# A change to a kernel

A Trainium2 kernel in raw Bass. Each change is traced through the code before it is run; then its result is given, and at the end why.

## The inputs

From the reference program:

~~~python
D_MODEL = 1024
BATCH = 1
SEQ = 256
DEPTH = 2
CHUNK = 64
N_MIXERS = 3
ROPE_THETA = 500000.0
EPS = 1e-6
NEG = -1e30
SWA_HEADS = 16
SWA_KV_HEADS = 2
SWA_HEAD_DIM = 64
SWA_WINDOW = 128
SWA_WINDOW_CHUNKS = SWA_WINDOW // CHUNK
SWA_ROT_DIM = SWA_HEAD_DIM // 4
SWA_QKV_DIM = (SWA_HEADS + 2 * SWA_KV_HEADS) * SWA_HEAD_DIM
SSM_D_INNER = 2 * D_MODEL
SSM_HEAD_DIM = 64
SSM_HEADS = SSM_D_INNER // SSM_HEAD_DIM
SSM_GROUPS = 8
SSM_STATE = 128
SSM_CONV = 4
SSM_BLOCK = CHUNK
SSM_CONV_DIM = SSM_D_INNER + 2 * SSM_GROUPS * SSM_STATE
SSM_IN_DIM = SSM_D_INNER + SSM_CONV_DIM + SSM_HEADS
MLA_HEADS = 16
MLA_Q_RANK = 768
MLA_KV_RANK = 256
MLA_NOPE_DIM = 64
MLA_ROPE_DIM = 32
MLA_V_DIM = 64
MLA_Q_BLOCK = 128
MLA_DOWN_DIM = MLA_Q_RANK + MLA_KV_RANK + MLA_ROPE_DIM
D_FF = 3584
N_EXPERTS = 8
TOP_K = 2
kernel_name = 'hybrid_swa_ssd_mla_moe_trunk'
~~~

The reference program's inputs, by name, type and shape:

~~~text
x: float32 [1, 256, 1024]
positions: int32 [1, 256]
ln_mix: float32 [2, 1024]
ln_ffn: float32 [2, 1024]
ln_final: float32 [1024]
swa_w_qkv: float32 [1, 1024, 1280]
swa_b_qkv: float32 [1, 1280]
swa_sinks: float32 [1, 16]
swa_w_o: float32 [1, 1024, 1024]
ssm_w_in: float32 [1, 1024, 6176]
ssm_conv_w: float32 [1, 4, 4096]
ssm_conv_b: float32 [1, 4096]
ssm_dt_bias: float32 [1, 32]
ssm_a_log: float32 [1, 32]
ssm_d: float32 [1, 32]
ssm_norm: float32 [1, 2048]
ssm_w_out: float32 [1, 2048, 1024]
mla_w_down: float32 [0, 1024, 1056]
mla_q_norm: float32 [0, 768]
mla_kv_norm: float32 [0, 256]
mla_w_uq: float32 [0, 768, 1536]
mla_w_ukv: float32 [0, 256, 2048]
mla_w_o: float32 [0, 1024, 1024]
ffn_w_gu: float32 [1, 1024, 7168]
ffn_w_down: float32 [1, 3584, 1024]
moe_w_router: float32 [1, 1024, 8]
moe_w_gu: float32 [1, 8, 1024, 7168]
moe_w_down: float32 [1, 8, 3584, 1024]
~~~

## The kernel

This version passes the check below. Parts that the changes do not touch are left out, as marked.

~~~python
import math
from contextlib import ExitStack
import numpy as np
import concourse.bass as bass
from concourse import mybir
ALU = mybir.AluOpType
ACT = mybir.ActivationFunctionType
F32 = mybir.dt.float32
# ... lines 9 to 14 stand in the diff
D = 1024
KD = D // P
EPS = 1e-6
CH = 64
HEADS, KV, HD = 16, 2, 64
PAIRS = HEADS // 2
QKV = (HEADS + 2 * KV) * HD
# ... lines 22 to 32 left out
G, REP, N = 8, 4, 128
SH = G * REP
CONV = 4
CT = (DI + 2 * G * N) // P
E = 8
RING = 6
SPLIT = 3
# ... lines 40 to 43 left out
SLOT = 2048
LAYER_CHUNKS = 6 * NJ
def build(nc, x, positions, ln_mix, ln_ffn, ln_final, swa_w_qkv, swa_b_qkv, swa_sinks, swa_w_o,
# ... lines 47 to 52 left out
    def sem(name):
        return ctx.enter_context(nc.semaphore(name))
    with ctx:
# ... lines 56 to 59 left out
        B0, C0 = DI + DI, DI + DI + G * N
# ... lines 61 to 72 left out
        for g in range(G):
# ... lines 74 to 82 left out
        GR0, SO0, MOE0 = Z0 + 8, Z0 + 8 + 2 * G, Z0 + 8 + 2 * G + KI // 2
        assert len(stream) == MOE0 and MOE0 % RING == 0 and LAYER_CHUNKS % RING == 0
        def phase(**shapes):
            with ExitStack() as held:
                return [held.enter_context(nc.sbuf_tensor(name, [P, *s[0]], s[1], align_bytes=ALIGN))[:]
                        for name, s in shapes.items()]
        ring = sb("ring", [P, RING, SLOT])
# ... lines 90 to 95 stand in the diff
        lo_ready = sem("lo_ready")
        chunk_used = sem("chunk_used")
        def loads_until(n):
            return sum(16 * len(stream[m]) for m in range(n % RING, n + 1, RING))
        slot_base = [loads_until(MOE0 - RING + r) for r in range(RING)]
        def chunk(n, w, depth=SPLIT):
            return tuple(v[:, n % d, 0:SLOT // w * w].rearrange("p (k n) -> p k n", n=w)
                         for v, d in ((w_hi, depth), (w_lo, SPLIT)))
        h = sb("h", [P, TT, D])
        xs = sb("xs", [P, TT, D])
        ident = sb("ident", [P, P])
        tri = sb("tri", [P, P])
        tri_lt = sb("tri_lt", [P, P])
# ... lines 109 to 116 left out
        dtb = sb("dtb", [P, SH])
        alog = sb("alog", [P, SH])
        dsk = sb("dsk", [P, SH])
        dtw = sb("dtw", [P, KD, SH])
# ... lines 121 to 125 left out
        sm = sb("sm", [P, TT, 4, HEADS])
        dts = sb("dts", [P, 12, 2 * SH])
        rt = sb("rt", [P, 16, TT * E])
        acol = dts[:, 10:12].rearrange("p a b -> p (a b)")
        root_table = sb("root_table", [P, 8])
        masked = sb("masked", [P, 1])
        zeros = sb("zeros", [P, 512])
# ... lines 133 to 140 left out
        qkv, kd, qT, kT, vmid, prob, pT, oT_hi, bias_q1 = phase(
            qkv=((TT, QKV), F32), kd=((TT, KV, 2, HD), F32), qT=((PAIRS, T), F32), kT=((KV, T), F32),
            vmid=((KV * HD,), F32), prob=((TT, HEADS, P), F32), pT=((HEADS, P), F32),
            oT_hi=((PAIRS, T), F32R), bias_q1=((512,), F32))
        oT_lo, = phase(oT_lo=((PAIRS, T), F32R))
        bias_q0 = prob[:].rearrange("p a b c -> p (a b c)")[:, 0:512]
        bias_kv = prob[:].rearrange("p a b c -> p (a b c)")[:, 512:768]
        rtmp = pT[:].rearrange("p a b -> p (a b)")[:, 0:4 * TT * HEADS // 2 * NF]
        vecs = pT[:, 8]
        cwr = pT[:, 9]
        gains0 = pT[:, 10]
        S_BANKS = {(0, 0): (1, 2), (0, 1): (3, 0), (1, 0): (4, 5), (1, 1): (6, 7)}
        O_BANK = {(0, 0): 1, (0, 1): 3, (1, 0): 4, (1, 1): 6}
        f_hT_hi, f_hT_lo = phase(f_hT_hi=((KF, T), F32R), f_hT_lo=((KF, T), F32R))
        f_sg, f_hh = xs[:, 0].rearrange("p (t n) -> p t n", t=TT), xs[:, 1].rearrange("p (t n) -> p t n", t=TT)
        z, y, acc, Xdt, arg, M, CBm, sq_out, U = phase(
            z=((G, TT, 256), F32), y=((G, TT, 256), F32), acc=((4, T), F32),
            Xdt=((TT, REP * 64), F32), arg=((3, REP, P), F32), M=((3, REP, P), F32), CBm=((3, P), F32),
            sq_out=((TT, 256), F32), U=((4, T + 3), F32))
        XC = xs[:].rearrange("p t (a b) -> p (t a b)", b=T).rearrange("p (s a b) -> p s a b", s=2, b=T)
        yT_hi, yT_lo = phase(yT_hi=((KI, T), F32R), yT_lo=((KI, T), F32R))
        sq_sums = rt[:, 10].rearrange("p (t g) -> p t g", t=TT)
        m_sg, m_hh, m_hT_hi, m_hT_lo, xgT_hi, xgT_lo, xg, yg, gain_row, cmp8 = phase(
# ... lines 164 to 169 stand in the diff
        sel_first, logits_T = m_sg[:, 0, 0:T].rearrange("p (t s) -> p t s", t=TT), m_sg[0:E, 1, 0:T]
        sel_last = cmp8[:].rearrange("p a t j -> p (a t j)").rearrange("p (t s) -> p t s", t=TT)
        sel_last_T = zeros[:, 0:T].rearrange("p (t s) -> p t s", t=TT)
        def of_part(t, q, part):
            return sm[:, t, q].rearrange("p (a x i) -> p x a i", a=2, x=2)[:, part]
        def inv_of(q):
            return st[:, q, 6:8]
# ... lines 177 to 182 left out
        x0_loaded, x1_loaded, ident_ready, gains0_loaded, gains0_T = map(
            sem, ("x0_loaded", "x1_loaded", "ident_ready", "gains0_loaded", "gains0_T"))
        gains0_sb, inv_ready = sem("gains0_sb"), sem("inv_ready")
        pos_loaded, vec_loaded, bc_loaded, bias_loaded, dtw_loaded = map(
            sem, ("pos_loaded", "vec_loaded", "bc_loaded", "bias_loaded", "dtw_loaded"))
        const_ready, vec_T, vec_sb = map(sem, ("const_ready", "vec_T", "vec_sb"))
        sq_done, var_done, sqrt_done, xs_done, xT_mm, hT_done, h_done = map(
            sem, ("sq_done", "var_done", "sqrt_done", "xs_done", "xT_mm", "hT_done", "h_done"))
        angle_done, trig_done, qkv_mm, qkv_sb, rope_done, qkT_mm, qkT_sb, s_mm, sm_sub, sm_exp = map(
            sem, ("angle_done", "trig_done", "qkv_mm", "qkv_sb", "rope_done", "qkT_mm", "qkT_sb", "s_mm",
                  "sm_sub", "sm_exp"))
        p_ready, pT_mm, pT_sb, o_mm, o_sb, wo_mm = map(
            sem, ("p_ready", "pT_mm", "pT_sb", "o_mm", "o_sb", "wo_mm"))
        fd_first, hn_done, hn_hi, hn_lo, inv_mm = map(sem, ("fd_first", "hn_done", "hn_hi", "hn_lo", "inv_mm"))
        f_gate, f_up, f_silu, f_h, f_T, f_Tsb = map(
# ... lines 198 to 205 stand in the diff
        r_logit, r_max, r_exp, r_sel, r_cnt, r_passes, r_slots = map(
            sem, ("r_logit", "r_max", "r_exp", "r_sel", "r_cnt", "r_passes", "r_slots"))
        rwg_ready, column_ready, so_first, raw_T, r_mm, r_sb, sel_ready, first_mm, first_hi = map(
            sem, ("rwg_ready", "column_ready", "so_first", "raw_T", "r_mm", "r_sb", "sel_ready", "first_mm", "first_hi"))
        last_ready, last_T, last_sb, y_left, y_right, back_mm, h_final, sq_final, y_added = map(
            sem, ("last_ready", "last_T", "last_sb", "y_left", "y_right", "back_mm", "h_final", "sq_final",
                  "y_added"))
        rows_ready, rows_sent, xg_loaded, xg_T, xg_hi, xg_lo = map(
            sem, ("rows_ready", "rows_sent", "xg_loaded", "xg_T", "xg_hi", "xg_lo"))
        m_silu, m_h, m_T, m_This, m_Tsb, m_y, m_ysb, y_stored, y_got_in = map(
            sem, ("m_silu", "m_h", "m_T", "m_This", "m_Tsb", "m_y", "m_ysb", "y_stored", "y_got_in"))
        y_free, zeros_ready, rows_cleared = map(sem, ("y_free", "zeros_ready", "rows_cleared"))
        out_ready, out_stored = map(sem, ("out_ready", "out_stored"))
        ffn_gain_loaded, gain_loaded = map(sem, ("ffn_gain_loaded", "gain_loaded"))
        hT_his, hT_los, o_los, f_This, c_yThi = map(sem, ("hT_his", "hT_los", "o_los", "f_This", "c_yThi"))
        block = ctx.enter_context(nc.Block())
        @block.sync
        def _(sp):
# ... lines 224 to 256 left out
        def _(pool_e):
            pool_e.memset(ident[:], 0.0)
            pool_e.drain()
            pool_e.affine_select(out=ident[:], in_=ident[:], compare_op=ALU.not_equal, fill=1.0, base=0,
                                 pattern=[[-1, P]], channel_multiplier=1).then_inc(ident_ready, 1)
            pool_e.memset(zeros[:], 0.0).then_inc(zeros_ready, 1)
            pool_e.memset(masked[:], -1e30)
            pool_e.memset(tri[:], 1.0)
            pool_e.memset(tri_lt[:], 1.0)
            pool_e.memset(ones[:], 1.0)
            pool_e.memset(jlt[:], 1.0)
            for i in range(NF):
                pool_e.memset(invf[:, i:i + 1], float(np.float32(THETA ** (-2.0 * i / ROT))))
# ... lines 270 to 272 left out
            pool_e.affine_select(out=tri[:], in_=tri[:], compare_op=ALU.is_ge, fill=0.0, base=0,
                                 pattern=[[1, P]], channel_multiplier=-1)
            pool_e.affine_select(out=tri_lt[:], in_=tri_lt[:], compare_op=ALU.is_ge, fill=0.0, base=-1,
# ... lines 276 to 286 left out
            pool_e.dma_start(dtw[:], block_of(ssm_w_in[0], 0, KD, C0 + G * N, SH)).then_inc(dtw_loaded, 16)
# ... lines 288 to 291 left out
            for i in range(2 * E + 2):
                for a in range(2):
                    pool_e.dma_start(xg_rows[i][:, 512 * a:512 * (a + 1)], zeros[:]).then_inc(rows_cleared, 16)
            for i in range(E - 1, 2 * E):
                for a in range(2):
                    pool_e.dma_start(y_rows[i][:, 512 * a:512 * (a + 1)], zeros[:]).then_inc(rows_cleared, 16)
            pool_e.wait_ge(rows_cleared, 2 * (3 * E + 3) * 16)
# ... lines 299 to 319 left out
        def _(act):
# ... lines 321 to 340 left out
            def ahead(n):
                while split[0] <= min(n, MOE0 - 1):
                    m = split[0]
                    act.wait_ge(slot_loaded[m % RING], loads_until(m))
                    if m >= SPLIT:
                        act.wait_ge(chunk_used, m - SPLIT + 1)
                    w = sum(p[3] * p[1] for p in stream[m])
                    act.activation(w_hi[:, m % SPLIT, 0:w], ring[:, m % RING, 0:w], ACT.Copy).then_inc(hi_ready, 1)
# ... lines 349 to 354 left out
            def norm_hi(q, pieces=range(4)):
                for i in pieces:
                    act.wait_ge(hT_done, 4 * q + i + 1)
                    part = (slice(None), slice((i % 2) * 4, (i % 2) * 4 + 4), slice((i // 2) * P, (i // 2 + 1) * P))
                    act.activation(hT_hi[part], hT[part], ACT.Copy).then_inc(hT_his, 1)
# ... lines 360 to 377 left out
            def heads_T(part):
                if part == 0:
                    act.wait_ge(qkT_mm, 1)
                    act.activation(kT.rearrange("p a (t n) -> p t a n", t=TT),
                                   bank[0][:].rearrange("p (t a n) -> p t a n", t=TT, a=KV), ACT.Copy).then_inc(qkT_sb, 1)
                for t in range(TT):
                    act.wait_ge(qkT_mm, 2 + 2 * part + t)
                    act.activation(qT[:, 4 * part:4 * part + 4, t * P:(t + 1) * P],
                                   bank[6 + t][:].rearrange("p (a b) -> p a b", b=P), ACT.Copy).then_inc(qkT_sb, 1)
            def exponentials(part, t):
                act.wait_ge(sm_sub, 2 * part + t + 1)
                act.activation(of_part(t, 2, part), of_part(t, 2, part), ACT.Exp)
                for p in range(2):
                    for i in range(4):
                        s = p * PAIRS + 4 * part + i
                        ins = act.activation(prob[:, t, s], bank[S_BANKS[part, t][p]][:, i * P:(i + 1) * P], ACT.Exp,
                                             scale=HD ** -0.5, bias=sm[:, t, 1, s:s + 1],
                                             accum_out=sm[:, t, 3, s:s + 1])
                ins.then_inc(sm_exp, 1)
            def weights_T(part, t):
                if part == 1:
                    act.wait_ge(o_mm, t + 1)
                for p in range(2):
                    act.wait_ge(pT_mm, 4 * part + 2 * t + p + 1)
                    s = p * PAIRS + 4 * t
                    act.activation(pT[:, s:s + 4, :], bank[S_BANKS[part, t][p]][:].rearrange("p (a b) -> p a b", b=P),
                                   ACT.Copy).then_inc(pT_sb, 1)
            def heads_out(part, t):
                act.wait_ge(o_mm, 2 * part + t + 1)
                act.activation(oT_hi[:, 4 * part:4 * part + 4, t * P:(t + 1) * P],
                               bank[O_BANK[part, t]][:].rearrange("p (a b) -> p a b", b=P), ACT.Copy).then_inc(o_sb, 1)
# ... lines 409 to 437 left out
            for j in range(NJ + 1):
                for b in range(TT):
                    if j < NJ:
# ... lines 441 to 444 left out
                        act.activation(f_sg[:, b], bank[b][:], ACT.Silu, scale=inv_of(1)[:, b:b + 1]).then_inc(f_silu, 1)
                    else:
                        ahead(FDN0 + 1)
                if j >= 1:
                    for b in range(TT):
                        act.wait_ge(f_T, 2 * (j - 1) + b + 1)
                        act.activation(f_hT_hi[:, 4 * (j - 1):4 * j, b * P:(b + 1) * P],
                                       bank[4 + b][:].rearrange("p (a b) -> p a b", b=P),
                                       ACT.Copy).then_inc(f_This, 1)
# ... lines 454 to 466 left out
            act.activation(dts[:, 5, 0:SH], alog[:], ACT.Exp).then_inc(c_ea, 1)
            act.wait_ge(c_nabs, 1)
            act.activation(dts[:, 2], dts[:, 1], ACT.Exp).then_inc(c_e, 1)
            act.wait_ge(c_u1, 1)
            act.activation(dts[:, 4], dts[:, 3], ACT.Ln).then_inc(c_ln, 1)
            for n in range(4):
                for t in range(TT):
                    i = 2 * n + t
                    ahead(Z0 + 2 * n + 3)
                    if n == 3:
                        act.wait_ge(hn_done, t + 1)
                        act.wait_ge(chunk_used, Z0 + 7 + t)
                        act.activation(hT_hi[:, 4 * t:4 * t + 4], hT[:, 4 * t:4 * t + 4], ACT.Copy).then_inc(hn_hi, 1)
                    act.wait_ge(*((c_z, n + 1), (chunk_used, Z0 + 2 * n + 2))[t])
                    act.activation(z[:, 2 * n:2 * n + 2, t], bank[i % 4][:].rearrange("p (g c) -> p g c", g=2),
                                   ACT.Silu, scale=inv_of(2)[:, t:t + 1]).then_inc(c_zs, 1)
            act.wait_ge(c_pad, 1)
            ahead(GR0 + 2)
            for s in range(G + 3):
                tiles = (2 * s, 2 * s + 1, KI + s, KI + G + s)
                if s < G:
                    for i in range(2):
                        act.wait_ge(*((c_proj, s + 1), (chunk_used, GR0 + 2 * s + 2))[i])
                        if s >= 1:
                            act.wait_ge(c_xc, 4 * s)
                        for a in (2 * i, 2 * i + 1):
                            act.activation(acc[:, a], bank[i][:, (a % 2) * T:(a % 2 + 1) * T], ACT.Copy,
                                           scale=cwT[:, CONV - 1, tiles[a]:tiles[a] + 1])
                        if s >= 1:
                            act.wait_ge(c_conv, s)
                        act.activation(U[:, 2 * i:2 * i + 2, 3:], bank[i][:].rearrange("p (a b) -> p a b", b=T),
                                       ACT.Copy).then_inc(c_u, 1)
                    ahead(GR0 + 2 * s + (3 if s < G - 1 else 4))
                    act.wait_ge(c_conv, s + 1)
                    if s >= 2:
                        act.wait_ge(c_cb, s - 1)
                    for i, ct in enumerate(tiles):
                        act.activation(XC[:, s % 2, i], acc[:, i], ACT.Silu,
                                       bias=vT[:, 48 + ct:49 + ct]).then_inc(c_xc, 1)
                if s >= G:
# ... lines 507 to 518 stand in the diff
                if g >= 0:
                    act.wait_ge(c_yT, g + 1)
                    for t in range(TT):
                        act.activation(sq_out[:, t], y[:, g, t], ACT.Square,
                                       accum_out=sq_sums[:, t, g:g + 1]).then_inc(c_sq, 1)
                    for k in range(2):
                        act.activation(yT_hi[:, 2 * g + k], bank[7][:, k * T:(k + 1) * T], ACT.Copy,
                                       scale=vT[:, 32 + 2 * g + k:33 + 2 * g + k]).then_inc(c_yThi, 1)
            ahead(MOE0 - 1)
            act.wait_ge(c_conv, G)
            act.wait_ge(c_sq, 2 * G)
# ... lines 530 to 532 left out
            def ahead_e(at, a, b, depth=HI):
                for c in range(a, b):
# ... lines 535 to 537 left out
                    act.activation(w_hi[:, c % HI], ring[:, c % RING], ACT.Copy).then_inc(hi_ready, 1)
            ahead_e(0, 0, 2, SPLIT)
            load_roots(3)
            for i in range(4):
                act.wait_ge(xT_mm, 12 + i + 1)
                part = (slice(None), slice((i % 2) * 4, (i % 2) * 4 + 4), slice((i // 2) * P, (i // 2 + 1) * P))
                act.activation(hT[part], bank[4 + i][:].rearrange("p (a b) -> p a b", b=P), ACT.Copy).then_inc(raw_T, 1)
            act.wait_ge(var_done, 4)
            act.activation(st[:, 3, 4:6], st[:, 3, 2:4], ACT.Sqrt).then_inc(sqrt_done, 1)
            act.activation(root_table[:, 5:6], ones[:, 5:6], ACT.Exp)
            act.wait_ge(r_mm, 1)
            act.activation(logits_T, bank[0][0:E, 0:T], ACT.Copy).then_inc(r_sb, 1)
            act.wait_ge(r_max, 1)
            act.activation(rt[:, 2], rt[:, 1], ACT.Exp).then_inc(r_exp, 1)
            for k in range(KD):
                act.wait_ge(first_mm, (1, 1, 2, 2, 3, 3, 4, 5)[k])
                act.activation(xgT_hi[:, k], first_rows[k], ACT.Copy,
                               scale=vT[:, 24 + k:25 + k]).then_inc(first_hi, 1)
            ahead_e(0, 2, SPLIT, SPLIT)
            ahead_e(0, SPLIT, LEAD)
            act.wait_ge(r_passes, 1)
            last = act.value_load(last_i[0:1, 0:1], min_val=E - 1, max_val=2 * E - 1)
            def rows_split(it):
                for i in range(2):
                    act.wait_ge(xg_T, it * 2 + (i + 1))
                    act.activation(xgT_hi[:, 4 * i:4 * i + 4], bank[i][:].rearrange("p (a b) -> p a b", b=P),
                                   ACT.Copy).then_inc(xg_hi, 1)
            act.sem_inc(m_ysb, 2)
            act.activation(root_table[:, 6:7], ones[:, 6:7], ACT.Silu)
            def expert(it, is_last):
                def m_hi(f):
                    act.wait_ge(m_T, it * NJ + (f + 1))
                    act.activation(m_hT_hi[:, 4 * f:4 * f + 4, :], bank[4 + f % 2][:].rearrange("p (a b) -> p a b", b=P),
                                   ACT.Copy).then_inc(m_This, 1)
# ... lines 572 to 588 left out
                if is_last:
                    act.wait_ge(last_T, 1)
                    act.activation(sel_last_T, bank[0][:, 0:T].rearrange("p (t s) -> p t s", t=TT), ACT.Copy
# ... lines 592 to 597 left out
                if is_last:
# ... lines 599 to 601 left out
                    act.activation(yg[:, 0:512], bank[6][:], ACT.Copy).then_inc(y_left, 1)
                    return
                ahead_e(it + 1, 0, LEAD)
                for i in range(2):
# ... lines 606 to 608 left out
                    act.activation(yg[:, 512 * i:512 * (i + 1)], bank[6 + i][:], ACT.Copy).then_inc(m_ysb, 1)
# ... lines 610 to 627 left out
        def _(pe):
# ... lines 629 to 639 left out
            pe.transpose(bank[0][:, 0:16], gains0[0:16, :], ident[0:16, 0:16]).then_inc(gains0_T, 1)
# ... lines 641 to 686 left out
            pe.transpose(bank[7][:, P:2 * P], cwr[:], ident[:]).then_inc(vec_T, 1)
# ... lines 688 to 798 left out
            def f_transposes(j):
                for b in range(TT):
# ... lines 801 to 803 left out
                    for a in range(4):
                        ins = pe.transpose(bank[4 + b][:, a * P:(a + 1) * P], f_hh[:, b, a * P:(a + 1) * P],
                                           ident[:])
# ... lines 807 to 846 left out
            for t in range(TT):
                for k in range(KD):
                    ins = pe.matmul(bank[6][:, t * SH:(t + 1) * SH], hT[:, k, t * P:(t + 1) * P], dtw[:, k, :],
                                    start=(k == 0), stop=(k == KD - 1))
            ins.then_inc(c_dt, 1)
            for n in range(1, 4):
                if n >= 2:
                    pe.wait_ge(c_zs, 2 * n - 2)
                if n == 2:
                    pe.wait_ge(inv_ready, 2)
                    for t in range(TT):
                        ins = pe.matmul(bank[5][:, t * P:(t + 1) * P], inv_of(2)[:, t:t + 1].to_broadcast([P, P]), ident[:],
                                        start=True, stop=True)
                    ins.then_inc(inv_mm, 1)
                times_1024(Z0 + 2 * n, hTs, [bank[(2 * n + t) % 4][:] for t in range(TT)], c_z)
            pe.wait_ge(c_dtA, 1)
            dtA = dts[:, 8].rearrange("p (t h) -> p t h", t=TT)
            pe.matmul(bank[7][:, 0:SH], tri[:], dtA[:, 0, :], start=True, stop=True)
# ... lines 865 to 870 stand in the diff
                    pe.wait_ge(c_yTsb, 2 * g)
                for k in range(2):
                    for t in range(TT):
                        ins = pe.transpose(bank[7][:, k * T + t * P:k * T + (t + 1) * P],
                                           y[:, g, t, k * P:(k + 1) * P], ident[:])
                ins.then_inc(c_yT, 1)
            def out_product(c, tiles=range(TT)):
                pe.wait_ge(c_yTsb, 2 * c + 2)
                return times_rows(SO0, (yT_hi, yT_lo), c, KI, tiles)
            for s in range(G + 2):
                if s < G:
                    if s >= 1:
                        pe.wait_ge(c_u, 2 * s)
                    for half in range(2):
# ... lines 885 to 888 left out
                        for i in range(4):
                            for k in range(4):
                                ins = product(bank[i // 2][:, (i % 2) * T:(i % 2 + 1) * T],
# ... lines 892 to 894 left out
                            if i == 3 or (i == 1 and half == 1):
                                ins.then_inc((c_proj, chunk_used)[i // 2], 1)
                if s == G:
                    pe.wait_ge(c_u, 2 * G)
# ... lines 899 to 903 left out
                if g >= 0:
                    pe.wait_ge(c_m, g + 1)
                    if g >= 1:
                        pe.wait_ge(c_yadd, g)
                    for r in range(REP):
                        xr = slice(r * 64, (r + 1) * 64)
                        pe.matmul(bank[6][:, r * 64:(r + 1) * 64], M[:, 0, r], Xdt[:, 0, xr],
                                  start=True, stop=True)
                        pe.matmul(bank[6][:, (REP + r) * 64:(REP + r + 1) * 64], M[:, 2, r], Xdt[:, 0, xr],
                                  start=True, stop=False)
                        ins = pe.matmul(bank[6][:, (REP + r) * 64:(REP + r + 1) * 64], M[:, 1, r],
                                        Xdt[:, 1, xr], start=False, stop=True)
                    ins.then_inc(c_y, 1)
                g = s - 1
                if 0 <= g < G:
                    if g >= 1:
# ... lines 920 to 930 stand in the diff
                        pe.wait_ge(c_xd, 2 * g)
                    for t in range(TT):
                        for i in range(2):
                            ins = pe.transpose(bank[2][:, t * T + i * P:t * T + (i + 1) * P],
                                               XC[:, g % 2, i, t * P:(t + 1) * P], ident[:])
                    ins.then_inc(c_xT, 1)
                    B_, C_ = XC[:, g % 2, 2], XC[:, g % 2, 3]
# ... lines 938 to 943 stand in the diff
                        out_product(c, (1,))
            for c in (3, 4):
                out_product(c)
            y_transposes(G - 1)
            out_product(5)
            out_product(6, (0,))
            out_product(7, (0,)).then_inc(so_first, 1)
            out_product(6, (1,))
            pe.wait_ge(h_done, 10)
# ... lines 953 to 965 left out
            for t in range(TT):
                ins = pe.transpose(bank[0][:, T + t * E:T + (t + 1) * E], logits_T[:, t * P:(t + 1) * P],
                                   ident[0:E, 0:E])
# ... lines 969 to 971 left out
            pe.matmul(bank[1][:, 0:E], tri_lt[:], chosen[:, 0, :], start=True, stop=True)
            pe.matmul(bank[1][:, E:2 * E], ones[:], chosen[:, 0, :], start=True, stop=False)
            pe.matmul(bank[1][:, E:2 * E], tri_lt[:], chosen[:, 1, :], start=False, stop=True).then_inc(r_cnt, 1)
# ... lines 975 to 985 left out
            def rows_transposed(it):
                pe.wait_ge(xg_loaded, it * 16 + 16)
                for k in range(KD):
                    ins = pe.transpose(bank[k // 4][:, (k % 4) * P:(k % 4 + 1) * P], xg[:, k * P:(k + 1) * P], ident[:])
                    if k % 4 == 3:
                        ins.then_inc(xg_T, 1)
            def expert(it, is_last):
                def have_e(c):
                    pe.wait_ge(lo_ready, it * LAYER_CHUNKS + (MOE0 + c + 1))
                def m_transposes(f):
# ... lines 996 to 998 left out
                    for a in range(4):
                        ins = pe.transpose(bank[4 + f % 2][:, a * P:(a + 1) * P], m_hh[:, f % 2, a * P:(a + 1) * P],
                                           ident[:])
# ... lines 1002 to 1054 left out
        def _(dve):
            def variance(n, src, var):
                dve.tensor_scalar(src[:, 2:4], src[:, 0:2], 1.0 / n, EPS, ALU.mult, ALU.add).then_inc(var, 1)
# ... lines 1058 to 1092 left out
            def norm_lo(q, i):
                dve.wait_ge(hT_his, 4 * q + i + 1)
                part = (slice(None), slice((i % 2) * 4, (i % 2) * 4 + 4), slice((i // 2) * P, (i // 2 + 1) * P))
                dve.tensor_tensor(hT_lo[part], hT[part], hT_hi[part].bitcast(F32), ALU.subtract).then_inc(hT_los, 1)
            split = [0]
            def ahead(n):
                while split[0] <= min(n, MOE0 - 1):
# ... lines 1100 to 1102 left out
                    dve.tensor_tensor(w_lo[:, m % SPLIT, 0:w], ring[:, m % RING, 0:w],
                                      w_hi[:, m % SPLIT, 0:w].bitcast(F32), ALU.subtract).then_inc(lo_ready, 1)
# ... lines 1105 to 1107 left out
            def raw_gain(q, i, gain_at):
                dve.wait_ge(xT_mm, 4 * q + i + 1)
                k = gain_at + 4 * (i % 2)
                dve.tensor_tensor(hT[piece(i)], bank[4 + i][:].rearrange("p (a b) -> p a b", b=P),
                                  vT[:, k:k + 4].unsqueeze(2).to_broadcast([P, 4, P]), ALU.mult).then_inc(hT_done, 1)
# ... lines 1113 to 1154 left out
            left, src = 2 * math.pi, trig[:, 0]
# ... lines 1156 to 1197 left out
            dve.tensor_tensor(rw[:], rw[:], vT[:, 24:32].unsqueeze(2).to_broadcast([P, KD, E]),
                              ALU.mult).then_inc(rwg_ready, 1)
            ahead(6)
            scale = HD ** -0.5
            def largest(part, t):
                for p in range(2):
                    dve.wait_ge(s_mm, 4 * part + 2 * t + p + 1)
                    s = p * PAIRS + 4 * part
                    dve.tensor_reduce(sm[:, t, 0, s:s + 4],
                                      bank[S_BANKS[part, t][p]][:].rearrange("p (a b) -> p a b", b=P), AXX, ALU.max)
                less = sinks[:].rearrange("p (a x i) -> p x a i", a=2, x=2)[:, part]
                dve.drain()
                dve.scalar_tensor_tensor(of_part(t, 1, part), of_part(t, 0, part), -scale, less, ALU.mult, ALU.min)
                dve.drain()
                dve.tensor_tensor(of_part(t, 2, part), of_part(t, 1, part), less, ALU.subtract).then_inc(sm_sub, 1)
            def normed(part, t):
                dve.wait_ge(sm_exp, 2 * part + t + 1)
                dve.tensor_tensor(of_part(t, 3, part), of_part(t, 3, part), of_part(t, 2, part), ALU.add)
# ... lines 1216 to 1218 left out
                for p in range(2):
                    s = p * PAIRS + 4 * part
                    dve.tensor_tensor(prob[:, t, s:s + 4], prob[:, t, s:s + 4],
                                      sm[:, t, 3, s:s + 4].unsqueeze(2).to_broadcast([P, 4, P]),
                                      ALU.mult).then_inc(p_ready, 1)
            def out_lo(part, t):
                dve.wait_ge(o_sb, 2 * part + t + 1)
                at = (slice(None), slice(4 * part, 4 * part + 4), slice(t * P, (t + 1) * P))
                dve.tensor_tensor(oT_lo[at], bank[O_BANK[part, t]][:].rearrange("p (a b) -> p a b", b=P),
                                  oT_hi[at].bitcast(F32), ALU.subtract).then_inc(o_los, 1)
# ... lines 1229 to 1250 left out
            def residual(t, n, ready):
                dve.wait_ge(*ready)
                hh = h[:, t, 512 * n:512 * (n + 1)]
                dve.tensor_tensor(hh, hh, bank[2 * t + n][:], ALU.add).then_inc(h_done, 1)
# ... lines 1255 to 1262 left out
            ahead(FGU0 + 1)
            raw_gain(1, 2, 16)
            raw_gain(1, 3, 16)
            norm_lo(1, 2)
            norm_lo(1, 3)
            dve.wait_ge(sq_done, 4)
# ... lines 1269 to 1274 stand in the diff
                    part = (slice(None), slice(4 * j, 4 * j + 4), slice(b * P, (b + 1) * P))
                    dve.tensor_tensor(f_hT_lo[part], bank[4 + b][:].rearrange("p (a b) -> p a b", b=P),
                                      f_hT_hi[part].bitcast(F32), ALU.subtract).then_inc(f_Tsb, 1)
            for j in range(NJ):
                ahead(FGU0 + 4 * j + 3)
                if j >= 1:
# ... lines 1281 to 1308 left out
            dve.memset(U[:, :, 0:3], 0.0).then_inc(c_pad, 1)
# ... lines 1310 to 1312 left out
            for t in range(TT):
                dve.scalar_tensor_tensor(by_t[0][:, t], bank[6][:, t * SH:(t + 1) * SH], inv_of(2)[:, t:t + 1], dtb[:],
                                         ALU.mult, ALU.add)
# ... lines 1316 to 1320 left out
            dve.tensor_scalar(v2[3], v2[2], 1.0, None, ALU.add).then_inc(c_u1, 1)
            dve.drain()
            dve.tensor_scalar(v2[6], v2[3], -1.0, None, ALU.add)
# ... lines 1324 to 1326 left out
            dve.tensor_tensor(v2[6], v2[6], v2[7], ALU.add)
# ... lines 1328 to 1333 left out
            dve.tensor_tensor(v2[6], v2[6], v2[7], ALU.add)
# ... lines 1335 to 1337 left out
            dve.scalar_tensor_tensor(v2[9], v2[0], 0.0, v2[6], ALU.max, ALU.add)
            dve.wait_ge(c_ea, 1)
            dve.drain()
            dve.scalar_tensor_tensor(by_t[8], by_t[9], -1.0,
                                     dts[:, 5, 0:SH].unsqueeze(1).to_broadcast([P, TT, SH]), ALU.mult,
# ... lines 1343 to 1345 left out
            for half in range(2):
                dve.tensor_tensor(hT[:, 4 * half:4 * half + 4], hT[:, 4 * half:4 * half + 4],
                                  bank[5][:, 0:T].unsqueeze(1).to_broadcast([P, 4, T]), ALU.mult).then_inc(hn_done, 1)
            ahead(GR0)
            for half in range(2):
                dve.wait_ge(hn_hi, half + 1)
                dve.tensor_tensor(hT_lo[:, 4 * half:4 * half + 4], hT[:, 4 * half:4 * half + 4],
                                  hT_hi[:, 4 * half:4 * half + 4].bitcast(F32), ALU.subtract).then_inc(hn_lo, 1)
            ahead(GR0 + 1)
# ... lines 1355 to 1362 stand in the diff
                if s < G:
                    dve.wait_ge(c_u, 2 * s + 2)
                    for tap in range(CONV - 1):
                        for i, ct in enumerate((2 * s, 2 * s + 1, KI + s, KI + G + s)):
                            ins = dve.scalar_tensor_tensor(acc[:, i], U[:, i, tap:tap + T], cwT[:, tap, ct:ct + 1],
                                                           acc[:, i], ALU.mult, ALU.add)
# ... lines 1369 to 1374 stand in the diff
                g = s - 2
                if 0 <= g < G:
                    dve.wait_ge(c_y, g + 1)
                    dve.tensor_tensor(y[:, g], y[:, g], bank[6][:].rearrange("p (t c) -> p t c", t=TT),
                                      ALU.add).then_inc(c_yadd, 1)
                    dve.drain()
                    dve.tensor_tensor(y[:, g], y[:, g], z[:, g], ALU.mult).then_inc(c_gated, 1)
# ... lines 1382 to 1396 stand in the diff
                    for t in range(TT):
                        xt = bank[2][:, t * T:(t + 1) * T].rearrange("p (r c) -> p r c", r=REP)
                        dve.tensor_tensor(Xdt[:, t].rearrange("p (r c) -> p r c", r=REP), xt,
                                          by_t[9][:, t, hs].unsqueeze(2).to_broadcast([P, REP, 64]), ALU.mult)
                        ins = dve.tensor_tensor(
                            y[:, g, t].rearrange("p (r c) -> p r c", r=REP), xt,
                            dsk[:, hs].unsqueeze(2).to_broadcast([P, REP, 64]), ALU.mult)
                    ins.then_inc(c_xd, 1)
                    dve.wait_ge(c_cb, g + 1)
                    cb = bank[3][:, 0:3 * P].rearrange("p (b c) -> p b c", b=3)
                    for t in range(TT):
                        dve.tensor_tensor(CBm[:, t], cb[:, 2 * t], tri[:], ALU.mult)
# ... lines 1409 to 1416 stand in the diff
                if g >= 0:
                    dve.wait_ge(c_sq, 2 * (g + 1))
                    dve.wait_ge(c_yThi, 2 * g + 2)
                    for k in range(2):
                        dve.scalar_tensor_tensor(yT_lo[:, 2 * g + k], bank[7][:, k * T:(k + 1) * T],
                                                 vT[:, 32 + 2 * g + k:33 + 2 * g + k],
                                                 yT_hi[:, 2 * g + k].bitcast(F32), ALU.mult,
                                                 ALU.subtract).then_inc(c_yTsb, 1)
            ahead(MOE0 - 1)
            dve.tensor_reduce(st[:, 4, 0:2], sq_sums, AXX, ALU.add)
            dve.drain()
            i = root(4, DI, st[:, 4], c_var, c_sqrt, 1, 1)
            def ahead_e(at, a, b):
                for c in range(a, b):
                    dve.wait_ge(hi_ready, at * LAYER_CHUNKS + (MOE0 + c + 1))
                    dve.wait_ge(chunk_used, at * LAYER_CHUNKS + (MOE0 + c - SPLIT + 1))
                    dve.tensor_tensor(w_lo[:, c % SPLIT], ring[:, c % RING], w_hi[:, c % HI].bitcast(F32),
                                      ALU.subtract).then_inc(lo_ready, 1)
            ahead_e(0, 0, 2)
            for t in range(TT):
                dve.wait_ge(*((so_first, 1), (chunk_used, SO0 + KI // 2))[t])
                for n in range(2):
                    hh = h[:, t, 512 * n:512 * (n + 1)]
                    dve.scalar_tensor_tensor(hh, bank[2 * t + n][:], i[:, t:t + 1], hh, ALU.mult,
                                             ALU.add).then_inc(h_done, 1)
# ... lines 1442 to 1449 left out
            dve.tensor_copy(r2[0], bank[0][:, T:T + TT * E])
            dve.drain()
            c = [cmp8[:, i].rearrange("p t (e j) -> p t e j", e=E) for i in range(2)]
            lj = r3[0].unsqueeze(2).to_broadcast([P, TT, E, E])
            le = r3[0].unsqueeze(3).to_broadcast([P, TT, E, E])
# ... lines 1455 to 1457 left out
            dve.tensor_tensor(c[1], c[1], jlt[:].unsqueeze(1).to_broadcast([P, TT, E, E]), ALU.mult)
            dve.drain()
            dve.tensor_tensor(c[0], c[0], c[1], ALU.add)
            dve.drain()
            dve.tensor_reduce(r3[3], c[0], AXX, ALU.add)
# ... lines 1463 to 1465 left out
            dve.tensor_reduce(rt[:, 7, 0:TT], r3[0], AXX, ALU.max)
            for i in range(2):
                dve.tensor_scalar(choice[:, i], r3[3], float(i), None, ALU.is_equal)
            dve.drain()
            dve.tensor_tensor(r3[1], r3[0], rt[:, 7, 0:TT].unsqueeze(2).to_broadcast([P, TT, E]), ALU.subtract)
            dve.drain()
            dve.tensor_tensor(r3[1], r3[1], inv.unsqueeze(2).to_broadcast([P, TT, E]), ALU.mult).then_inc(r_max, 1)
# ... lines 1473 to 1475 left out
            dve.scalar_tensor_tensor(rt[:, 11, 0:TT], r3[5][:, :, 0], -FAR, place[:, :, 0], ALU.mult, ALU.add)
# ... lines 1477 to 1482 left out
            dve.tensor_reduce(rt[:, 9, 0:1], bank[0][:, 0:E], AXX, ALU.max)
            dve.tensor_scalar(r3[6], place, P - 0.5, float((E - 1) * P), ALU.is_gt, ALU.mult)
            dve.drain()
            dve.tensor_scalar(rt[:, 9, 1:2], rt[:, 9, 0:1], P + 0.5, float(E), ALU.is_gt, ALU.mult)
            dve.tensor_tensor(r3[6], r3[6], first_slot[:], ALU.add)
            dve.drain()
            dve.tensor_scalar(last_i[:], rt[:, 9, 1:2], float(E - 1), None, ALU.add).then_inc(r_passes, 1)
            dve.tensor_tensor(r3[6], r3[6], place, ALU.add)
            dve.drain()
            dve.tensor_tensor(by_choice[:], choice[:], r3[6].unsqueeze(1).to_broadcast([P, 2, TT, E]), ALU.mult)
# ... lines 1493 to 1529 left out
            def rows_added(i, t):
                dve.wait_ge(y_got_in, 16 * TT * (i + 1))
                dve.scalar_tensor_tensor(h[:, t], xs[:, t], gates[:, i, t:t + 1], h[:, t], ALU.mult,
                                         ALU.add).then_inc(y_added, 1)
            def rows_split(it):
                for i in range(2):
                    dve.wait_ge(xg_hi, it * 2 + (i + 1))
                    dve.tensor_tensor(xgT_lo[:, 4 * i:4 * i + 4], bank[i][:].rearrange("p (a b) -> p a b", b=P),
                                      xgT_hi[:, 4 * i:4 * i + 4].bitcast(F32), ALU.subtract).then_inc(xg_lo, 1)
            def expert(it, is_last):
                def m_lo(f):
                    dve.wait_ge(m_This, it * NJ + (f + 1))
                    dve.tensor_tensor(m_hT_lo[:, 4 * f:4 * f + 4, :],
                                      bank[4 + f % 2][:].rearrange("p (a b) -> p a b", b=P),
                                      m_hT_hi[:, 4 * f:4 * f + 4, :].bitcast(F32), ALU.subtract).then_inc(m_Tsb, 1)
# ... lines 1545 to 1588 left out
            for n in range(2):
                for t in range(TT):
                    dve.wait_ge(back_mm, 2 * n + t + 1)
                    hh = h[:, t, 512 * n:512 * (n + 1)]
                    dve.tensor_tensor(hh, hh, bank[2 * n + t][:], ALU.add).then_inc(h_final, 1)
# ... lines 1594 to 1617 left out
~~~

## The check

Each version is built for the chip and then run in the instruction-level simulator with its race detector on. The run must end, and the outputs must be finite and agree with the reference within bounds. A version can fail by a data race, a semaphore race, a deadlock, NaN or inf, wrong values, a read of memory that it has not written, or a refusal by the build. The simulator fills memory that was never written with NaN and refuses most reads of bytes that still belong to an earlier tile. The race detector takes semaphore waits and drains, with what follows from them, as order. Queue order serves between TensorE's matmuls and transposes, except in the row-tile case below; on another engine it does not order a compute instruction's write after an earlier compute instruction's read, whatever the distance. It also counts as data races, when nothing orders them, two engines on one PSUM bank and 32-partition quadrant, reads included; two matmuls from different row tiles of one tiling mode into one bank and quadrant; and two Pool instructions in which different Q7 cores both read or both write the same 16 partitions, the cores being counted from each operand's start partition. A wait on an engine's compute instruction covers its earlier compute instructions. Most reads of SBUF or PSUM bytes last written under another tensor's name are refused, padding included.

## Change 1, to the kernel above

~~~diff
--- before.py
+++ after.py
@@ -9,6 +9,7 @@
 F32R = mybir.dt.float32r
 I32 = mybir.dt.int32
 AXX = mybir.AxisListType.X
+AXXY = mybir.AxisListType.XY
 P = 128
 T = 256
 TT = T // P
@@ -90,6 +91,8 @@
         w_lo = sb("w_lo", [P, SPLIT, SLOT], F32R)
         _, hT, hT_hi, hT_lo = phase(w_hi_dense=((SPLIT, SLOT), F32R), hT=((KD, T), F32), hT_hi=((KD, T), F32R),
                                     hT_lo=((KD, T), F32R))
+        _, decay_mov, decay_stat = phase(w_hi_again=((SPLIT, SLOT), F32R), decay_mov=((TT, REP, P), F32R),
+                                         decay_stat=((2, 3, P), F32R))
         w_hi = sb("w_hi", [P, HI, SLOT], F32R)
         slot_loaded = [sem(f"slot_loaded{r}") for r in range(RING)]
         hi_ready = sem("hi_ready")
@@ -164,6 +167,10 @@
             m_sg=((2, 512), F32), m_hh=((2, 512), F32), m_hT_hi=((KF, P), F32R), m_hT_lo=((KF, P), F32R),
             xgT_hi=((KD, P), F32R), xgT_lo=((KD, P), F32R), xg=((D,), F32), yg=((D,), F32),
             gain_row=((D,), F32), cmp8=((2, TT, E * E), F32))
+        part_masks = sm[:].rearrange("p a b c -> p (a b c)")
+        top, bot, not_bot, upper, lower = (part_masks[:, i:i + 1] for i in range(5))
+        of_head, of_group = part_masks[:, 8:8 + REP], part_masks[:, 16:16 + G]
+        decay_of = zeros[:, 0:3 * P].rearrange("p (b s) -> p b s", b=3)
         bank = [ctx.enter_context(nc.psum_tensor(f"bank{i}", [P, 512], F32)) for i in range(8)]
         FIRST_AT = [(2, 0), (2, 1), (3, 0), (3, 1), (4, 0), (4, 1), (5, 0), (6, 0)]
         first_rows = [bank[b][:, P * a:P * (a + 1)] for b, a in FIRST_AT]
@@ -198,8 +205,10 @@
             sem, ("f_gate", "f_up", "f_silu", "f_h", "f_T", "f_Tsb"))
         c_dt, c_nabs, c_e, c_u1, c_ln, c_ea, c_dtA, c_acol, c_z, c_zs = map(
             sem, ("c_dt", "c_nabs", "c_e", "c_u1", "c_ln", "c_ea", "c_dtA", "c_acol", "c_z", "c_zs"))
-        c_proj, c_u, c_pad, c_conv, c_xc, c_xT, c_cb, c_abc, c_xd, c_arg, c_exp, c_m, c_y, c_yadd = map(
-            sem, ("c_proj", "c_u", "c_pad", "c_conv", "c_xc", "c_xT", "c_cb", "c_abc", "c_xd", "c_arg",
+        c_sums, c_sumsT, c_parts, c_stat, c_abx, c_exp0 = map(
+            sem, ("c_sums", "c_sumsT", "c_parts", "c_stat", "c_abx", "c_exp0"))
+        c_proj, c_u, c_pad, c_conv, c_xc, c_xT, c_cb, c_abc, c_xd, c_exp, c_m, c_y, c_yadd = map(
+            sem, ("c_proj", "c_u", "c_pad", "c_conv", "c_xc", "c_xT", "c_cb", "c_abc", "c_xd",
                   "c_exp", "c_m", "c_y", "c_yadd"))
         c_gated, c_sq, c_var, c_sqrt, c_yT, c_yTsb = map(
             sem, ("c_gated", "c_sq", "c_var", "c_sqrt", "c_yT", "c_yTsb"))
@@ -507,12 +516,20 @@
                     ahead(SO0 + 2 * (s - G + 1))
                 g = s - 1
                 if 0 <= g < G:
-                    act.wait_ge(c_arg, g + 1)
-                    act.activation(arg[:, 0:2], arg[:, 0:2], ACT.Exp)
-                    for r in range(REP):
-                        ins = act.activation(arg[:, 2, r], bank[5][:, r * P:(r + 1) * P], ACT.Exp,
-                                             bias=acol[:, 2 * SH + g * REP + r:2 * SH + g * REP + r + 1])
-                    ins.then_inc(c_exp, 1)
+                    if g == 0:
+                        act.wait_ge(c_parts, 1)
+                        act.activation(decay_stat[:, 0], decay_of, ACT.Copy, scale=of_group[:, 0:1]).then_inc(c_stat, 1)
+                    if g >= 1:
+                        act.wait_ge(c_m, g)
+                    act.wait_ge(c_abc, g + 1)
+                    act.activation(arg[:, 0], bank[4][:].rearrange("p (r t) -> p r t", r=REP), ACT.Exp
+                                   ).then_inc(c_exp0, 1)
+                    act.activation(arg[:, 1], bank[5][:].rearrange("p (r t) -> p r t", r=REP), ACT.Exp)
+                    act.wait_ge(c_abx, g + 1)
+                    act.activation(arg[:, 2], bank[4][:].rearrange("p (r t) -> p r t", r=REP), ACT.Exp).then_inc(c_exp, 1)
+                    if g + 1 < G:
+                        act.activation(decay_stat[:, (g + 1) % 2], decay_of, ACT.Copy,
+                                       scale=of_group[:, g + 1:g + 2]).then_inc(c_stat, 1)
                 if s < G:
                     ahead(GR0 + 2 * s + 4)
                 g = s - 3
@@ -865,6 +882,10 @@
             pe.matmul(bank[7][:, SH:2 * SH], tri[:], dtA[:, 1, :], start=True, stop=True)
             pe.matmul(bank[7][:, 2 * SH:3 * SH], ones[:], dtA[:, 0, :], start=True, stop=True).then_inc(c_acol, 1)
             pe.wait_ge(c_zs, 6)
+            pe.wait_ge(c_sums, 1)
+            for b in range(3):
+                ins = pe.transpose(bank[6][:, b * P:(b + 1) * P], M[:, 0, b], ident[:])
+            ins.then_inc(c_sumsT, 1)
             def y_transposes(g):
                 pe.wait_ge(c_gated, g + 1)
                 if g >= 1:
@@ -920,11 +941,9 @@
                         pe.wait_ge(c_exp, g)
                     else:
                         pe.wait_ge(c_zs, 8)
+                    pe.wait_ge(c_stat, g + 1)
                     for t in range(TT):
-                        for r in range(REP):
-                            ins = pe.matmul(bank[4 + t][:, r * P:(r + 1) * P],
-                                            dtA[:, t, g * REP + r:g * REP + r + 1].to_broadcast([P, P]), tri[:],
-                                            start=True, stop=True)
+                        ins = pe.matmul(bank[4 + t][:], decay_stat[:, g % 2, t], decay_mov[:, t], start=True, stop=True)
                     ins.then_inc(c_abc, 1)
                     pe.wait_ge(c_xc, 4 * (g + 1))
                     if g >= 1:
@@ -938,6 +957,8 @@
                     pe.matmul(bank[3][:, 0:T], B_[:, 0:P], C_, start=True, stop=True)
                     pe.matmul(bank[3][:, T:T + P], B_[:, P:T], C_[:, P:T], start=True,
                               stop=True).then_inc(c_cb, 1)
+                    pe.wait_ge(c_exp0, g + 1)
+                    pe.matmul(bank[4][:], decay_stat[:, g % 2, 2], decay_mov[:, 1], start=True, stop=True).then_inc(c_abx, 1)
                 if s == G:
                     pe.wait_ge(c_xd, 2 * G)
                     for c in range(3):
@@ -1269,6 +1290,15 @@
             variance(D, st[:, 1], var_done)
             ahead(FGU0 + 2)
             inverse(st[:, 1], sqrt_done, 2, inv_ready)
+            dve.tensor_reduce(top, ident[:, 0:64], AXX, ALU.add)
+            dve.tensor_reduce(bot, ident[:, 64:P], AXX, ALU.add)
+            quarters = ident[:].rearrange("p (a b c) -> p a b c", a=2, b=2)
+            dve.tensor_reduce(upper, quarters[:, :, 0, :], AXXY, ALU.add)
+            dve.tensor_reduce(lower, quarters[:, :, 1, :], AXXY, ALU.add)
+            dve.tensor_reduce(of_head, ident[:].rearrange("p (j r) -> p r j", r=REP), AXX, ALU.add)
+            dve.tensor_reduce(of_group, ident[:].rearrange("p (q g i) -> p g q i", q=4, g=G), AXXY, ALU.add)
+            dve.drain()
+            dve.tensor_scalar(not_bot, bot, -1.0, None, ALU.mult)
             def f_lo(j):
                 for b in range(TT):
                     dve.wait_ge(f_This, 2 * j + b + 1)
@@ -1355,8 +1385,30 @@
             dve.wait_ge(c_acol, 1)
             dve.tensor_copy(acol[:, 0:2 * SH], bank[7][:, 0:2 * SH])
             dve.drain()
-            dve.tensor_tensor(acol[:, 2 * SH:3 * SH], bank[7][:, 2 * SH:3 * SH], acol[:, 0:SH], ALU.subtract)
-            dve.drain()
+            dve.tensor_tensor(acol[:, 2 * SH:3 * SH], acol[:, 0:SH], bank[7][:, 2 * SH:3 * SH], ALU.subtract)
+            dve.drain()
+            sums = acol[:, 0:3 * SH].rearrange("p (b h) -> p b h", b=3).unsqueeze(2).to_broadcast([P, 3, 4, SH])
+            dve.tensor_copy(M[:, 0, 0:3].rearrange("p b (q h) -> p b q h", q=4), sums).then_inc(c_sums, 1)
+            def decay_parts():
+                dve.wait_ge(c_sumsT, 1)
+                whole = bank[6][:, 0:3 * P].rearrange("p (b s) -> p b s", b=3)
+                left = M[:, 1, 0:3]
+                dve.tensor_copy(decay_stat[:, 1], whole)
+                dve.drain()
+                rounded = decay_stat[:, 1].bitcast(F32)
+                dve.tensor_tensor(left, whole, rounded, ALU.subtract)
+                dve.drain()
+                dve.tensor_scalar(left, left, lower, None, ALU.mult)
+                dve.drain()
+                dve.scalar_tensor_tensor(left, rounded, upper, left, ALU.mult, ALU.add)
+                dve.drain()
+                dve.wait_ge(rows_cleared, 2 * (3 * E + 3) * 16)
+                dve.tensor_scalar(decay_of, left, bot, top, ALU.mult, ALU.add)
+                dve.tensor_scalar(M[:, 2, 0:TT], left[:, 0:TT], top, not_bot, ALU.mult, ALU.add)
+                dve.drain()
+                dve.tensor_tensor(decay_mov, M[:, 2, 0:TT].unsqueeze(2).to_broadcast([P, TT, REP, P]),
+                                  of_head.unsqueeze(1).unsqueeze(3).to_broadcast([P, TT, REP, P]),
+                                  ALU.mult).then_inc(c_parts, 1)
             dve.wait_ge(c_zs, 8)
             ahead(GR0 + 2)
             for s in range(G + 3):
@@ -1369,6 +1421,8 @@
                         if tap < CONV - 2:
                             dve.drain()
                     ins.then_inc(c_conv, 1)
+                    if s == 0:
+                        decay_parts()
                     ahead(GR0 + 2 * s + (3 if s < G - 1 else 4))
                 if s >= G:
                     ahead(SO0 + 2 * (s - G + 1))
@@ -1382,15 +1436,6 @@
                 g = s - 1
                 if 0 <= g < G:
                     hs = slice(g * REP, (g + 1) * REP)
-                    dve.wait_ge(c_abc, g + 1)
-                    if g >= 1:
-                        dve.wait_ge(c_m, g)
-                    for t in range(TT):
-                        for r in range(REP):
-                            ins = dve.tensor_scalar(arg[:, t, r], bank[4 + t][:, r * P:(r + 1) * P],
-                                                    acol[:, t * SH + g * REP + r:t * SH + g * REP + r + 1], 0.0,
-                                                    ALU.subtract, ALU.min)
-                    ins.then_inc(c_arg, 1)
                     dve.wait_ge(c_xT, g + 1)
                     if g >= 1:
                         dve.wait_ge(c_y, g)
@@ -1409,8 +1454,10 @@
                     dve.tensor_copy(CBm[:, 2], cb[:, 1]).then_inc(c_xd, 1)
                     dve.drain()
                     dve.wait_ge(c_exp, g + 1)
-                    dve.tensor_tensor(M[:], arg[:], CBm[:].unsqueeze(2).to_broadcast([P, 3, REP, P]),
-                                      ALU.mult).then_inc(c_m, 1)
+                    for b in range(3):
+                        ins = dve.scalar_tensor_tensor(M[:, b], arg[:, b], 1.0,
+                                                       CBm[:, b].unsqueeze(1).to_broadcast([P, REP, P]), ALU.min, ALU.mult)
+                    ins.then_inc(c_m, 1)
                 if s < G:
                     ahead(GR0 + 2 * s + 4)
                 g = s - 3
~~~

### Trace

1. Hunks, in order.
- `AXXY` constant.
- A phase holding `decay_mov` and `decay_stat` past `w_hi_again`.
- Masks in `sm`; `decay_of` in `zeros`.
- Semaphores: six added, `c_arg` removed.
- ACT: decay exponentials straight from banks 4, 5, 4, plus the `decay_stat` writes.
- PE: three transposes into bank 6.
- PE: two F32R matmuls replace eight narrow ones, and a cross matmul goes into bank 4.
- DVE: masks built from `ident` early in the FFN.
- DVE: sign of `acol[:, 2*SH:]` flipped, a copy into `M`, and `decay_parts`.
- DVE: argument block removed, clamp moved into the `M` product.

2. Placement. `w_hi_again` has the size of `w_hi_dense`, so `decay_mov` starts where `hT` starts. `decay_mov` is 2*4*128*4 = 4096 bytes and `decay_stat` 2*3*128*4 = 3072; the sum of 7168 lies inside `hT`'s 8192. There is no space growth, and `hT_hi` and `hT_lo` stay untouched. Stream loads use only `m % SPLIT`, slots 0 to 2, below this region.

3. Is `hT` still wanted when `decay_parts` runs? Its printed late readers are the `c_dt` matmuls, DVE's in-place `hn_done` multiplies, ACT's `hn_hi` copies and DVE's `hn_lo` subtractions. DVE has waited `hn_hi`; its own reads precede the drain after the `acol` copy; `c_sumsT` is a later PE instruction than `c_dt`. The operands of the GR `product` are left out; the hi/lo copies just made are what such a product takes. Next, `raw_T` writes `hT` after `xT_mm` 13 and up, behind every decay matmul on PE. It writes all four pieces before the logits, so the bytes return under their own name.

4. Masks. `top` is 1 for p<64 and `bot` for p>=64. `upper` covers columns 0-31 and 64-95, `lower` the others. `of_head` reduces [P,4,32], giving p%4==r. `of_group` reduces [P,8,4,4] over XY, giving (p%32)//4==g. Outputs are [P,1], [P,4] and [P,8], three free dims at most on input. Do they overwrite live `sm`? Columns 0-23 are t=0 q=0 and part of q=1; ACT's bias reads of q=1 end before `sm_exp`, which `normed` waits on. `not_bot` follows a drain.

5. Sums. `acol` gets A0, A1 and A0-total. After a drain they are copied as [P,3,4,32] into `M[:, 0, 0:3]`, then `c_sums`=1. PE transposes three [128,128] blocks into bank 6 columns 0-383. The bank's previous content, the `c_dt` result, was read by DVE before the `dtA` matmuls could run, so bank 6 is free. `M` overlies old FFN bytes, whose PE reads precede `c_acol`.

6. Can the new `c_sums` wait close a cycle? DVE needs `hn_hi` 2, which ACT gives after `chunk_used` Z0+8; PE has already consumed that z chunk. ACT's `ahead(Z0+9)` needs `chunk_used` Z0+7, also past. `c_acol` is posted just before the wait. No later PE work is needed, so it releases.

7. `decay_parts` at s=0. `decay_stat[:, 1]` takes the rounded sums; `left` becomes whole minus rounded, then times `lower`, then plus rounded times `upper`, with a drain between dependent operations. Rows q=0,2 hold the high part, q=1,3 the low. `decay_of` = 1 for q=0,1 and the sums for q=2,3. `M[:, 2, 0:2]` = sums for q=0,1 and -1 for q=2,3. `decay_mov` multiplies by `of_head` over [P,2,4,128], three free dims like the old `M` product. Each operation reads at most one PSUM tensor.

8. Is `zeros` still being read by clearing DMAs? The DMA count is (2E+2)*2+(E+1)*2 = 54, or 864 increments; `2 * (3 * E + 3) * 16` = 864. The wait takes the full total. Later printed use, `sel_last_T`, writes first and is behind `last_T`. Any other use of `zeros` sits in left-out lines.

9. Values. With group g selected, p = 32q+4g+r, so the sum is A_t(hi+lo) - A_s(hi+lo). Blocks 0 and 1 give A(t)-A(s). The cross product uses `decay_stat[:, ., 2]` and `decay_mov[:, 1]`: A1(t)-(A0(s)-total) = A1(t)+total-A0(s). The sign flip is therefore consistent. The split keeps two rounded parts of each sum.

10. Loop trips.
- g=0: ACT waits `c_parts` 1, writes slot 0, `c_stat`=1; PE fills banks 4 and 5, `c_abc`=1. ACT reads bank 4, `c_exp0`=1, then bank 5; PE writes bank 4 only after `c_exp0`, `c_abx`=1; ACT reads it, `c_exp`=1, writes slot 1, `c_stat`=2.
- g=3: PE waits `c_exp` 3 and `c_stat` 4, slot 1. ACT's rewrite of slot 0 follows `c_abx` 4, behind g=2's reads.
- g=7: no further slot write, `c_stat` ends at 8.
DVE's earlier reads of slot 1 precede `c_parts`.

11. The removed DVE block took `c_abc` and `c_m` waits with it. ACT now waits `c_m` g before writing `arg`; `c_m` sits on the last of three products and covers the earlier ones. DVE still waits `c_exp` before reading `arg`, and `c_y` g before `M` is rewritten. At g=0, `M` was last read by PE before `c_sumsT` and by DVE before several drains. Does ACT's `c_m` wait deadlock? At s=2 it needs `c_m` 1, from DVE's s=1, which needs `c_exp` 1 and `c_cb` 1, both already reachable. It does not.

12. Clamp after the exponential. For s>t the argument is positive and exp can be very large, possibly inf; `min` with 1.0 makes it 1, and `CBm[:, 0:2]` is zero there by `tri`. An inf would not reach `M`. Whether the decay span exceeds the exp range depends on inputs not printed, and the check asks finiteness of outputs. Cross arguments are at most about 0.

13. Legality. The stationary is 128 columns, the moving operand 512, and the output one full fp32 bank, the limit the Trainium skill gives for a matmul. The moving view is [P,4,128] against a [P,512] output, equal in element count and contiguous. ACT takes [P,1] scale pointers from SBUF, which the Trainium skill's ScalarE page permits.

14. Weighing. No certain fault was found. The riskiest new access is the overlay of `decay_stat` on `hT`, closed by `dve.wait_ge(c_sumsT, 1)` and the earlier `dve.wait_ge(hn_hi, half + 1)`. What remains is the possible inf inside `arg` and unseen uses of `zeros` or `sm`. The forecast is a pass.

Verdict before the run: it passes the check (chance of passing: 77 in 100).

### Result

The version produced NaN or inf.

~~~text
NonfiniteError: dt.float32@bank4_set:[[512, 128], [1, 512]]_acted has 1159 nonfinite elements, 1.76849365234375%
~~~

## Trying a fix

Step 12 foresaw this: with s>t the argument is positive, and Exp taken straight from bank 4 overflows before `ALU.min` acts. The message's 1159 nonfinite elements are 1.7685% of its 128 by 512; it stops there, at the activation, without waiting for outputs. A repair must bound the arguments of blocks 0 and 1 before Exp, in bank 5 too; a clamp does it.

~~~diff
--- before.py
+++ after.py
@@ -522,8 +522,6 @@
                     if g >= 1:
                         act.wait_ge(c_m, g)
-                    act.wait_ge(c_abc, g + 1)
-                    act.activation(arg[:, 0], bank[4][:].rearrange("p (r t) -> p r t", r=REP), ACT.Exp
-                                   ).then_inc(c_exp0, 1)
-                    act.activation(arg[:, 1], bank[5][:].rearrange("p (r t) -> p r t", r=REP), ACT.Exp)
+                    act.wait_ge(c_exp0, g + 1)
+                    act.activation(arg[:, 0:2], arg[:, 0:2], ACT.Exp)
                     act.wait_ge(c_abx, g + 1)
                     act.activation(arg[:, 2], bank[4][:].rearrange("p (r t) -> p r t", r=REP), ACT.Exp).then_inc(c_exp, 1)
@@ -1437,4 +1435,11 @@
                 if 0 <= g < G:
                     hs = slice(g * REP, (g + 1) * REP)
+                    dve.wait_ge(c_abc, g + 1)
+                    if g >= 1:
+                        dve.wait_ge(c_m, g)
+                    for t in range(TT):
+                        ins = dve.tensor_scalar(arg[:, t], bank[4 + t][:].rearrange("p (r t) -> p r t", r=REP),
+                                                0.0, None, ALU.min)
+                    ins.then_inc(c_exp0, 1)
                     dve.wait_ge(c_xT, g + 1)
                     if g >= 1:
~~~

Exp of blocks 0 and 1 now sees at most 0; the cross block is about 0 or less. `c_exp0` follows both DVE reads, so the cross matmul may rewrite bank 4 and ACT may work in place. `c_m` orders the new writes after the last product's reads, and `c_exp` keeps bank 5 until ACT has gone past `c_exp0`. No wait cycle appears, and no space is added. Left-out uses of `zeros`, `sm` or `hT`, and the rounding of the split sums, remain the risk. Chance of passing: 82 in 100.

The patched version passed the check.

The pass confirms that clamping banks 4 and 5 before Exp removes the fault; the patched version was not run on a chip. The message names bank 4 alone, all 512 columns of it, which two of the decay Exps read. The cross block got no clamp and passes, so the Exp of block 0 was the one reported. That block 1 in bank 5 needs its clamp too is inferred from the same arithmetic, since the failing run stopped before it. The wide matmuls stay, but ACT no longer reads blocks 0 and 1 straight from the banks: two DVE operations per group return. `c_exp0` now follows both clamps, so the cross matmul also waits for bank 5's, which it does not need. `ALU.min` with 1.0 stays and is redundant for blocks 0 and 1.

## Why change 1 failed

The deciding rule is the check's: NaN or inf fails a version, and the run shows that this covers an engine's result on the way, not only the outputs. Before the change, `ALU.subtract, ALU.min` with 0.0 in the removed DVE block bounded every argument of blocks 0 and 1. By the code's arithmetic min(inf, 1.0) is 1 and `CBm` is 0 there, so a chip's outputs should stay finite. The patch removes the inf that the check rejects, and should leave those outputs as they were.

The trace in hindsight. Step 12 went wrong. It saw the mechanism, then closed it with "An inf would not reach `M`" and "the check asks finiteness of outputs". Both quoted statements are true, but they do not clear the version: the check's list of failures names "NaN or inf" without limiting them to outputs. The step also set the span aside as depending on inputs not printed, although the removed clamp showed that the earlier code bounded the argument before Exp, and the diff's own `ALU.min` with 1.0 concedes that values above 1 can occur.

Step 11 listed the waits that left with the removed block, but not its clamp. Step 14 then ranked the `hT` overlay as the riskiest access and reduced the inf to a remainder. The patched version keeps that overlay as it was and passes. The counts in steps 2, 8 and 10 hold on recount.

To carry over. When a clamp or mask moves from before an Exp to after it, bound the Exp's argument over the entries masked later too, because this check rejects an inf in an intermediate result even if a later min discards it.
